# A change to a kernel

A Trainium2 kernel in Tile. Each change is traced through the code before it is run; then its result is given, and at the end why.

## The inputs

From the reference program:

~~~python
D_MODEL = 2048
BATCH = 1
SEQ = 256
DEPTH = 2
N_A = DEPTH // 2
N_B = DEPTH - N_A
MIX_W = D_MODEL
MEM_HEADS = 4
MEM_HEAD_DIM = 128
MEM_W = MEM_HEADS * MEM_HEAD_DIM
CHUNK = 128
G_HEADS = 12
G_DIM = 128
G_W = G_HEADS * G_DIM
MLA_HEADS = 12
NOPE_DIM = 128
ROPE_DIM = 64
V_DIM = 128
Q_RANK = 512
KV_RANK = 512
Q_BLOCK = 128
ROPE_THETA = 10000.0
D_FF = 5632
CONV_W = 3
EPS = 1e-6
kernel_name = "yoco_gmlp_mla_memxattn_convffn"
_drawn_inputs = setup_inputs
def setup_inputs(seed: int = 0) -> dict:
    key = jax.random.key(seed)
    ks = jax.random.split(key, 26)
    def nrm(k, shape, scale):
        return jax.random.normal(k, shape, jnp.float32) * scale
    def gain(k, shape):
        return 1.0 + 0.05 * jax.random.normal(k, shape, jnp.float32)
    D = D_MODEL
    return {
        "x": nrm(ks[0], (BATCH, SEQ, D), 1.0),
        "mem": nrm(ks[1], (BATCH, 256, D), 1.0),
        "positions": (jnp.arange(SEQ, dtype=jnp.int32)[None, :]
                      + jax.random.randint(ks[2], (BATCH, 1), 0, 1024, dtype=jnp.int32)),
        "g_mix": gain(ks[3], (DEPTH, D)),
        "g_ffn": gain(ks[4], (DEPTH, D)),
        "g_final": gain(ks[5], (D,)),
        "w_in_a": nrm(ks[6], (N_A, D, 2 * G_W + MEM_W), D ** -0.5),
        "g_v": gain(ks[7], (N_A, G_W)),
        "w_sp": nrm(ks[8], (N_A, G_HEADS, CHUNK, CHUNK), CHUNK ** -0.5),
        "b_sp": 1.0 + 0.1 * jax.random.normal(ks[9], (N_A, G_HEADS, CHUNK), jnp.float32),
        "g_kv": gain(ks[10], (D,)),
        "w_kv_a": nrm(ks[11], (D, KV_RANK + ROPE_DIM), D ** -0.5),
        "g_kv_lat": gain(ks[12], (KV_RANK,)),
        "w_in_b": nrm(ks[13], (N_B, D, Q_RANK + MEM_W), D ** -0.5),
        "g_q_lat": gain(ks[14], (N_B, Q_RANK)),
        "w_uq": nrm(ks[15], (N_B, Q_RANK, MLA_HEADS * (NOPE_DIM + ROPE_DIM)), Q_RANK ** -0.5),
        "w_uk": nrm(ks[16], (N_B, KV_RANK, MLA_HEADS, NOPE_DIM), KV_RANK ** -0.5),
        "w_uv": nrm(ks[17], (N_B, KV_RANK, MLA_HEADS, V_DIM), KV_RANK ** -0.5),
        "g_mem": gain(ks[18], (DEPTH, D)),
        "w_mem_kv": nrm(ks[19], (DEPTH, D, 2 * MEM_W), D ** -0.5),
        "w_out": nrm(ks[20], (DEPTH, MIX_W, D), MIX_W ** -0.5),
        "w_ffn_up": nrm(ks[21], (DEPTH, D, 2 * D_FF), D ** -0.5),
        "conv_w": nrm(ks[22], (DEPTH, CONV_W, 2 * D_FF), CONV_W ** -0.5),
        "conv_b": nrm(ks[23], (DEPTH, 2 * D_FF), 0.01),
        "w_ffn_down": nrm(ks[24], (DEPTH, D_FF, D), D_FF ** -0.5),
    }
def setup_inputs(seed=0):
    import zlib
    import numpy as np
    out = dict(_drawn_inputs(seed))
    spreads = {}
    factors = {'g_v': 3.061,
     'g_kv': 5.241,
     'g_kv_lat': 5.228,
     'g_q_lat': 8.0,
     'g_mem': 8.0,
     'conv_b': 6.249}
    for name, (base, spread) in spreads.items():
        noise = np.random.default_rng([zlib.crc32(name.encode()), seed]).standard_normal(out[name].shape)
        drawn = base * np.exp(spread * noise) if base else spread * noise
        out[name] = __import__('jax').numpy.asarray(drawn.astype(out[name].dtype))
    for name, factor in factors.items():
        out[name] = (out[name] * factor).astype(out[name].dtype)
    return out
~~~

## The kernel

This version passes the check below. Parts that the changes do not touch are left out, as marked.

~~~python
import math
from contextlib import ExitStack, nullcontext
import concourse.bass as bass
import concourse.tile as tile
from concourse import mybir
from concourse.masks import make_identity
F32 = mybir.dt.float32
F32R = mybir.dt.float32r
I32 = mybir.dt.int32
BF16 = mybir.dt.bfloat16
AF = mybir.ActivationFunctionType
ALU = mybir.AluOpType
AX = mybir.AxisListType
P = 128
D = 2048
S = 256
NB = D // P
GH = 12
GW = GH * 128
MH = 4
MW = 512
FF = 5632
FB = FF // P
QR = 512
KR = 512
ROPE = 64
HALF = ROPE // 2
THETA = 10000.0
EPS = 1e-6
# ... lines 30 to 38 stand in the diff
        e = math.floor(math.log2(rest)) if rest > 0 else 0
        q = 2.0 ** (e - bits + 1)
        p = math.floor(rest / q) * q
        pieces.append(p)
        rest -= p
        if rest <= 0:
            break
    return pieces
def two_pi_pieces(scale, bits, count):
    from fractions import Fraction
    digits = Fraction(
        "6.283185307179586476925286766559005768394338798750211641949889184615632812572417997256069650684234136"
    ) * Fraction(scale)
    out = []
    rest = digits
    for _ in range(count):
        e = 0
        while Fraction(2) ** (e + 1) <= rest:
            e += 1
        while Fraction(2) ** e > rest:
            e -= 1
        q = Fraction(2) ** (e - bits + 1)
        p = (rest // q) * q
        out.append(float(p))
        rest -= p
    return out
class Pending(list):
    def some(self):
        for f in self.pop(0) if self else ():
            f()
    def ask(self, steps, counts):
        for n in counts:
            self.append(steps[:n])
            steps = steps[n:]
        assert not steps
class Turn:
    def __init__(self, nc, p, small, n):
        self.nc, self.p, self.n = nc, p, n
        self.small = small.rearrange("p (b n c) -> p b n c", b=4, c=32)
    def squares(self, first, count):
        src = self.p[:, first * P : (first + count) * P].rearrange("p (n b c) -> p n b c", n=count, b=4)
        self.nc.vector.transpose(self.small[:, :, first : first + count, :].rearrange("p b n c -> p n b c"), src)
    def place(self, q, b):
        lanes = lambda i: slice(32 * i, 32 * i + 32)
        out = self.p[lanes(b)].rearrange("p (n q c) -> p n q c", n=self.n, q=4)[:, :, q, :]
        self.nc.sync.dma_start(out=out, in_=self.small[lanes(q), b])
    def places(self):
        return [lambda q=q, b=b: self.place(q, b) for q in range(4) for b in range(4)]
class Kernel:
    def __init__(self, ctx, tc, t, out):
# ... lines 89 to 91 left out
        self.pending = Pending()
# ... lines 93 to 97 left out
    def uid(self, s):
        self.n += 1
        return f"{s}_{self.n}"
# ... lines 101 to 104 left out
    def chunk(self, src, nk, ncol, gains=None, twice=False, place=PLACE):
        nc, n = self.nc, nk * ncol
        raw = self.wp.tile([P, 1024], F32, tag="raw", name=self.uid("raw"), bufs=4)
        hi = self.wp.tile([P, 1088], F32R, tag="whi", name=self.uid("whi"), bufs=4)
        lo = self.wp.tile([P, 1088], F32R, tag="wlo", name=self.uid("wlo"), bufs=4)
        hi, lo = (x[:, place : place + 1024] for x in (hi, lo))
        view = lambda x: x[:, :n].rearrange("p (k c) -> p k c", k=nk)
        nc.sync.dma_start(out=view(raw), in_=src)
        self.pending.some()
        if twice:
            both = hi[:, : 2 * n].rearrange("p (k o c) -> p k o c", o=2, c=ncol)
            for k in range(nk):
                r, h = view(raw)[:, k, :], both[:, k, 0, :]
                nc.scalar.activation(h, r, AF.Copy, scale=gains[k])
                nc.vector.scalar_tensor_tensor(both[:, k, 1, :], r, gains[k], h.bitcast(F32), ALU.mult, ALU.subtract)
            return hi[:, : 2 * n].rearrange("p (k c) -> p k c", k=nk)
        if gains is None:
            nc.scalar.activation(hi[:, :n], raw[:, :n], AF.Copy)
            nc.vector.tensor_tensor(lo[:, :n], raw[:, :n], hi[:, :n].bitcast(F32), ALU.subtract)
        else:
            for k in range(nk):
                s = slice(k * ncol, (k + 1) * ncol)
                nc.scalar.activation(hi[:, s], raw[:, s], AF.Copy, scale=gains[k])
                nc.vector.scalar_tensor_tensor(lo[:, s], raw[:, s], gains[k], hi[:, s].bitcast(F32), ALU.mult, ALU.subtract)
        return view(hi), view(lo)
    def both_halves(self, src, gain):
        nc = self.nc
        raw = self.wp.tile([P, 1024], F32, tag="raw", name=self.uid("raw"), bufs=4)
        hi = self.wp.tile([P, 1088], F32R, tag="whi", name=self.uid("whi"), bufs=4)
        lo = self.wp.tile([P, 1088], F32R, tag="wlo", name=self.uid("wlo"), bufs=4)
        raw = raw.rearrange("p (o c) -> p o c", o=2)
        hi, lo = (x[:, : 2 * (512 + PLACE)].rearrange("p (o c) -> p o c", o=2)[:, :, :512] for x in (hi, lo))
        src = src.rearrange("p k (o c) -> p (k o) c", o=2)
        def load(o, engine=nc.sync, c=slice(0, 512)):
            engine.dma_start(out=raw[:, o, c], in_=src[:, o, c])
        def parts(o, c=slice(0, 512)):
            nc.scalar.activation(hi[:, o, c], raw[:, o, c], AF.Copy, scale=gain)
            nc.vector.scalar_tensor_tensor(lo[:, o, c], raw[:, o, c], gain, hi[:, o, c].bitcast(F32), ALU.mult, ALU.subtract)
# ... lines 143 to 146 left out
    def mm_fm(self, jobs):
        mm = self.nc.tensor.matmul
        for acc, wh, wl, x, first, last in jobs:
            mm(acc, wh, x[:, :S], start=first, stop=False)
            mm(acc, wh, x[:, S:], start=False, stop=False)
        for acc, wh, wl, x, first, last in jobs:
            mm(acc, wl, x[:, :S], start=False, stop=last)
    def gemm_fm(self, src, kbs, nblk, rhs, evict, nk=2, gain=None, hooks={}):
        banks = [self.psum() for _ in range(nblk // 2)]
        accs = [bank[:, i * S : (i + 1) * S] for bank in banks for i in range(2)]
        chunks = list(range(0, len(kbs), nk))
        for c0 in range(0, len(chunks), 2):
            jobs = []
            for c in chunks[c0 : c0 + 2]:
                g = None if gain is None else [gain(kbs[c + i]) for i in range(nk)]
                hi, lo = self.chunk(src(kbs[c], nk), nk, nblk * P, g)
                for b in range(nblk):
                    cols = slice(b * P, (b + 1) * P)
                    for i in range(nk):
                        kk = c + i
                        first = kk == 0 and b % 2 == 0
                        jobs.append((accs[b], hi[:, i, cols], lo[:, i, cols], rhs(kbs[kk]), first, kk == len(kbs) - 1 and b % 2 == 1))
            self.mm_fm(jobs)
            for c in range(c0, min(c0 + 2, len(chunks))):
                for f in hooks.get(c, ()):
                    f()
        for b, bank in enumerate(banks):
            evict(2 * b, bank.rearrange("p (b s) -> p b s", b=2))
    def mm_tm(self, acc, x, tb, wh, wl, first, last):
        mm = self.nc.tensor.matmul
        xh, xl = x[:, tb * P : (tb + 1) * P], x[:, S + tb * P : S + (tb + 1) * P]
        mm(acc, xh, wh, start=first, stop=False)
        mm(acc, xh, wl, start=False, stop=False)
        mm(acc, xl, wh, start=False, stop=last)
    def gemm_tm(self, src, nkb, ncol, lhs, evict, nk=2, gain=None, hooks={}, late=0):
        accs = [self.psum() for _ in range(3 if late else 2)]
        nch = nkb // nk
        order = lambda *engines: self.tc.manual_schedule(engines=set(engines)) if late else nullcontext()
        ET = mybir.EngineType
        def half(c, tb, hi, lo):
            for i in range(nk):
                k = c * nk + i
                self.mm_tm(accs[tb][:, :ncol], lhs(k), tb, hi[:, i, :], lo[:, i, :], k == 0, k == nkb - 1)
        def columns(c, hi, lo, h):
            s = slice(h * S, (h + 1) * S)
            for i in range(nk):
                k = c * nk + i
                self.mm_tm(accs[1 + h][:, :S], lhs(k), 1, hi[:, i, s], lo[:, i, s], k == 0, k == nkb - 1)
        kept = []
        with order(ET.PE):
            for c in range(nch):
                g = None if gain is None else [gain(c * nk + i) for i in range(nk)]
                hi, lo = self.chunk(src(c * nk, nk), nk, ncol, g, place=0)
                half(c, 0, hi, lo)
# ... lines 201 to 203 left out
                elif not late:
                    half(c, 1, hi, lo)
                else:
                    kept.append((c, hi, lo))
                for f in hooks.get(c, ()):
                    f()
            with order(ET.DVE, ET.Activation):
                if late:
                    evict(0, accs[0])
                    for h in range(2):
                        for c, hi, lo in kept:
                            columns(c, hi, lo, h)
                        evict(1 + h, accs[1 + h])
                else:
                    for tb in range(2):
                        evict(tb, accs[tb])
    def raw_load(self, src):
        raw = self.wp.tile([P, 1024], F32, tag="raw", name=self.uid("raw"), bufs=4)
        self.nc.sync.dma_start(out=raw.rearrange("p (k c) -> p k c", k=2), in_=src)
        self.pending.some()
        return raw
    def weight_parts(self, raw):
        nc, n = self.nc, raw.shape[-1]
        hi, lo = (self.wp.tile([P, 1088], F32R, tag=tag, name=self.uid(tag), bufs=4)[:, :n] for tag in ("whi", "wlo"))
        nc.scalar.activation(hi, raw, AF.Copy)
        nc.vector.tensor_tensor(lo, raw, hi.bitcast(F32), ALU.subtract)
        view = lambda x: x.rearrange("p (k c) -> p k c", c=512)
        return view(hi), view(lo)
    def block_sums(self, pool, fp, hv):
        nc = self.nc
        sums = self.tmp(fp, [P, 2, S], "c", 3).rearrange("p a (b s) -> p (a b) s", b=2)
        a11, a21, a12, a22 = hv[:, 0, :P], hv[:, 0, P:], hv[:, 1, :P], hv[:, 1, P:]
        for i, (x, y, op) in enumerate(
            ((a21, a22, ALU.add), (sums[:, 0, :], a11, ALU.subtract), (a11, a21, ALU.subtract), (a12, sums[:, 1, :], ALU.subtract))
        ):
            nc.vector.tensor_tensor(sums[:, i, :], x, y, op)
        s7 = self.tmp(pool, [P, 2, 4, P], "s7", len(SEVEN), F32R)
        nc.scalar.activation(s7[:, 0], sums, AF.Copy)
        nc.vector.tensor_tensor(s7[:, 1], sums, s7[:, 0].bitcast(F32), ALU.subtract)
        return s7
    def three(self, acc, x, w, start=False, stop=False):
        mm = self.nc.tensor.matmul
        (xh, xl), (wh, wl) = x, w
        mm(acc, xh, wh, start=start, stop=False)
        mm(acc, xh, wl, start=False, stop=False)
        mm(acc, xl, wh, start=False, stop=stop)
    def gemm_seven(self, dn, passes, h, s7, total, fresh, pool, raw7):
        nc = self.nc
# ... lines 252 to 263 stand in the diff
            if not seven(i):
                blocks[i] = [self.raw_load(src(i, c)) for c in range(2)]
                return
            raw = blocks[i] = raw7()
            row = lambda j: self.rows(dn, half * 1024, 1024)(2 * m + j, 1).rearrange("p k (c n) -> p (k c) n", c=2)
            nc.sync.dma_start(out=raw[:, 0:2, :], in_=row(0))
            for c in range(2):
                nc.sync.dma_start(out=raw[:, 3 - c, :], in_=row(1)[:, c, :])
# ... lines 272 to 283 stand in the diff
                raws = [raws[:, 0, :], flat(raws[:, 2:4, :])] + [flat(t) for t in early.pop(i)]
# ... lines 285 to 291 stand in the diff
            half, m = steps[i]
            parts = ready.pop(i)
            pick = lambda w, j: (w[0][:, j, :], w[1][:, j, :])
            if begins[i]:
                for key in ((0, 0), (0, 1), (1, 0), (1, 1)):
                    out[key] = self.psum()
            if not seven(i):
                for c in range(2):
                    for tb in range(2):
                        for j in range(2):
                            first, last = begins[i] and j == 0, ends[i] and j == 1
                            self.three(out[tb, c], block(2 * m + j, tb), pick(parts[c], j), first, last)
                return
            first, last = i == heavy[half][0], i == heavy[half][-1]
            if first:
                for key in (1, 5, 6, 7):
                    side[key] = self.psum()
# ... lines 309 to 322 stand in the diff
        def combined(half, p):
            to = {(tb, c): place(half, tb, c) for tb in range(2) for c in range(2)}
            small = lambda tag: self.tmp(pool, [P, 2, S], tag, 2).rearrange("p a s -> p (a s)")
            t = {}
            def first():
                t[1] = to[0, 0] if fresh else small("a")
                nc.scalar.activation(t[1], p[1], AF.Copy)
                t[6] = small("a")
                add(t[6], t[1], p[6])
            def row():
                t[5] = to[0, 1] if fresh else small("hv")
                add(t[5], t[6], p[5])
            def column():
                t[7] = to[1, 0] if fresh else small("hv")
                add(t[7], t[6], p[7])
# ... lines 338 to 366 stand in the diff
        nc = self.nc
        nc.scalar.activation(hl[:, :S], x, AF.Copy)
        nc.vector.tensor_tensor(hl[:, S:], x, hl[:, :S].bitcast(F32), ALU.subtract)
    def split_pair(self, hl, x):
        nc = self.nc
        nc.scalar.activation(hl[:, :, :S], x, AF.Copy)
        nc.vector.tensor_tensor(hl[:, :, S:], x, hl[:, :, :S].bitcast(F32), ALU.subtract)
    def split_gain(self, hl, x, g):
        nc = self.nc
        nc.scalar.activation(hl[:, :S], x, AF.Copy, scale=g)
        nc.vector.scalar_tensor_tensor(hl[:, S:], x, g, hl[:, :S].bitcast(F32), ALU.mult, ALU.subtract)
    def rstd(self, out, sums, n, pool, tag):
        nc = self.nc
        shape = list(out.shape)
        v = self.tmp(pool, shape, tag + "v", 1)
        r = self.tmp(pool, shape, tag + "r", 1)
        q = self.tmp(pool, shape, tag + "q", 1)
        nc.vector.tensor_scalar(v, sums, 1.0 / n, EPS, ALU.mult, ALU.add)
# ... lines 385 to 388 left out
        nc.vector.scalar_tensor_tensor(out, q, 1.5, r, ALU.add, ALU.mult)
# ... lines 390 to 392 left out
        acc = self.constant_product(self.ones_r, hl)
        self.rstd(out, acc, n, self.cp, "rb")
    def constant_product(self, left, hl):
        acc = self.psum()[:, :S]
# ... lines 397 to 399 left out
    def square_add(self, ssum, x, first, pool):
# ... lines 401 to 403 left out
        if first:
            nc.gpsimd.tensor_tensor(ssum, q[:, 0, :], q[:, 1, :], ALU.add)
        else:
            for i in range(2):
                nc.gpsimd.tensor_tensor(ssum, ssum, q[:, i, :], ALU.add)
# ... lines 409 to 423 left out
    def masks(self):
# ... lines 425 to 434 left out
        for h in range(2):
            nc.vector.tensor_tensor(self.fold[:, h * ROPE : (h + 1) * ROPE], i2[:, 0, :], i2[:, 1, :], ALU.add)
        self.mask = cp.tile([P, 3 * P], F32, name="mask")
        nc.gpsimd.memset(self.mask, 0.0)
        for o in (0, 2 * P):
            part = self.mask[:, o : o + P]
            nc.gpsimd.affine_select(
                out=part, in_=part, compare_op=ALU.is_ge, fill=-1e30, base=0, pattern=[[-1, P]], channel_multiplier=1
# ... lines 443 to 449 left out
    def rope_tables(self, la):
# ... lines 451 to 454 left out
        for i, v in enumerate(INV_FREQ):
# ... lines 456 to 466 left out
        pos, k = (self.tmp(la, [P, 2, S], "u", 2) for _ in range(2))
# ... lines 468 to 472 left out
        for scale, pieces in ((4096.0, two_pi_pieces(4096, 7, 9)), (1.0, two_pi_pieces(1, 10, 5))):
            nc.vector.tensor_scalar(k, ang, 1.0 / (2 * math.pi * scale), magic, ALU.mult, ALU.add)
            nc.vector.tensor_scalar(k, k, magic, None, ALU.subtract)
            for p in pieces:
                nc.vector.scalar_tensor_tensor(ang, k, -p, ang, ALU.mult, ALU.add)
# ... lines 478 to 483 left out
        nc.vector.tensor_scalar(self.cosT, k, -2.0, 1.0, ALU.mult, ALU.add)
        nc.vector.tensor_scalar(self.sinT, sn, sign, None, ALU.mult)
    def squares(self, total, x, h, pool):
        nc = self.nc
        x = x[:, 4 * h : 4 * h + 4, :]
        if h == 0:
            nc.scalar.activation(total, x, AF.Square)
# ... lines 491 to 493 left out
        nc.vector.tensor_tensor(total, total, sq, ALU.add)
    def both_sums(self, total, pool):
        nc = self.nc
        ssum = self.tmp(pool, [P, S], "ssum0", 2)
        nc.vector.tensor_tensor(total[:, 0:2], total[:, 0:2], total[:, 2:4], ALU.add)
        nc.vector.tensor_tensor(ssum, total[:, 0, :], total[:, 1, :], ALU.add)
        acc = self.psum()
        for tb in range(2):
# ... lines 502 to 511 left out
        for tb in range(2):
# ... lines 513 to 525 left out
    def start(self):
# ... lines 527 to 534 left out
        with tc.tile_pool(name="st", bufs=1) as st:
            self.gp = st
            first = st.tile([P, NG + NB * S], F32, name="memT")
            self.gT = first[:, :NG]
            mT = first[:, NG:].rearrange("p (k s) -> p k s", k=NB)
# ... lines 540 to 543 left out
            def mem(k, n, engine=nc.sync):
                cols = slice(NG + k * S if k else 0, NG + (k + n) * S)
                engine.dma_start(out=first[:, cols], in_=t["mem"][:, cols])
# ... lines 547 to 552 left out
            call = lambda f, *a: lambda: f(*a)
            sums = lambda x, parts, *hs: [call(self.squares, parts, x, h, st) for h in hs]
            kept = {}
            def ask(name, parts):
                kept[name] = self.both_sums(parts, st)
# ... lines 558 to 570 left out
            def ev(l, tb, acc):
                nc.scalar.activation(self.mv[l][:, tb, :], acc, AF.Copy, scale=mrt[:, tb : tb + 1])
# ... lines 573 to 575 left out
            banks = [self.psum() for _ in range(4)]
            accs = [bank[:, i * S : (i + 1) * S] for bank in banks[:2] for i in range(2)]
            hooks = {
                3: sums(mT, mparts, 0) + [self.keep_gains], 7: sums(mT, mparts, 1), 8: [call(load, 0)], 10: [call(load, 1)],
                11: sums(mT, mparts, 2), 12: [call(load, 2)], 14: [call(load, 3)], 15: sums(mT, mparts, 3) + [call(ask, "m", mparts)],
# ... lines 581 to 596 left out
            for k in range(NB):
                wload, parts, hi, lo = ahead[k] if k < 4 else weights(k)
                if k == 0:
                    nc.scalar.activation(xparts[:, 0, 0:1], self.ones[:, 0:1], AF.Copy)
# ... lines 601 to 605 left out
                else:
# ... lines 607 to 610 left out
                    order = (1, 0) if k < 3 else (whole,)
                    if k < 4:
                        self.split(mhl[:, k, :], mT[:, k, :])
                    elif k % 2 == 0:
                        self.split_pair(mhl[:, k : k + 2, :], mT[:, k : k + 2, :])
                    for o in order:
                        parts(o)
                cols = lambda x, b: x[:, 1, b * P : (b + 1) * P]
                self.mm_fm([(accs[b], cols(hi, b), cols(lo, b), m(k), k == 0 and b % 2 == 0, k == NB - 1 and b % 2 == 1) for b in range(4)])
# ... lines 620 to 625 left out
                for f in hooks.get(k, ()):
                    f()
            late = []
            hooks = (
                {
                    0: [self.masks, call(columns, "m", mrt)],
                    1: [call(rows, "m", mrb)],
                    2: [lambda: [ev(0, tb, banks[2 + tb]) for tb in range(2)], lambda: [ek(0, 2 * b, pair(banks[b])) for b in range(2)]],
                    **{3 + i: [call(operand, i)] for i in range(5)},
                },
                {
                    0: [lambda: [f() for f in late], call(operand, 5)], 1: [call(operand, 6)] + sums(self.x, xparts, 0), 2: [call(operand, 7)] + sums(self.x, xparts, 1),
                    3: sums(self.x, xparts, 2), 4: sums(self.x, xparts, 3), 5: [call(ask, "x", xparts), call(key_parts, 0)],
                    6: [lambda: nc.sync.dma_start(out=self.cT, in_=t["conv"]), call(columns, "x", self.rt)],
                    7: [call(rows, "x", self.rb), call(key_parts, 2)],
# ... lines 641 to 643 left out
            self.gemm_fm(self.rows(w[1], MW, MW), list(range(NB)), MH, m, lambda b, acc: late.append(call(ek, 1, b, acc)), gain=g, hooks=hooks[0])
            self.gemm_tm(self.rows(w[1], 0, MW), NB, MW, m, lambda tb, acc: ev(1, tb, acc), gain=g, hooks=hooks[1])
    def memory_scores(self, l, h, q, pool, p):
        nc = self.nc
        acc = self.psum()
# ... lines 649 to 667 left out
        for sb in range(2):
            nc.scalar.activation(p[:, sb], p[:, sb], AF.Copy, scale=den[:, sb : sb + 1])
# ... lines 670 to 675 left out
    def add_residual(self, j, acc):
        x = self.x[:, j : j + 2, :]
        self.nc.vector.tensor_tensor(x, acc, x, ALU.add)
# ... lines 679 to 690 left out
                self.split_gain(self.xhl(j + i, 1)[:, 0, :], x[:, i, :], gain(j + i))
        self.square_add(self.ssum, x, j == 0, self.mb)
    def w_out(self, l, hl, order, hooks={}):
        self.new_hl()
        def group(g):
            def evict(b, acc):
                self.add_residual(4 * g + b, acc)
                self.next_operand(4 * g + b, lambda j: self.gain("g_ffn", l * NB + j))
            self.gemm_fm(self.rows(self.t["w_out"][l], g * 512, 512), order, 4, lambda k: hl[:, k, :], evict, hooks=hooks if g == 0 else {})
        for g in range(4):
            group(g)
    def ffn(self, l, sums, total, fresh, raw7, after=None, hooks={}, tokens=None):
        nc, t = self.nc, self.t
        rb = self.tmp(self.cp, [P, S], "rbc", 2)
        xhl, ssum = self.xhl, self.ssum
# ... lines 706 to 712 stand in the diff
                h = self.ap.tile([P, NB, 512], F32R, tag="big", name=self.uid("h"))
                def conv(b, acc):
                    a = self.tmp(fp, [P, 2, S], "a", 2)
                    self.scaled(a, acc, rb)
                    c = self.tmp(fp, [P, 2, S], "c", 3)
                    for i in range(2):
                        w = lambda j: self.cT[:, l, j, b + i : b + i + 1]
                        nc.scalar.activation(c[:, i, :], a[:, i, :], AF.Identity, scale=w(2), bias=w(3))
                        for j in (1, 0):
                            o = c[:, i, 2 - j :]
                            nc.vector.scalar_tensor_tensor(o, a[:, i, : S - 2 + j], w(j), o, ALU.mult, ALU.add)
                    return c
                for g in range(g0, g0 + ng):
                    gate = self.tmp(fp, [P, 4, S], "gate", 2)
                    def eg(b, acc):
                        c = conv(4 * g + b, acc)
                        nc.scalar.activation(gate[:, b : b + 2, :], c, AF.Silu)
                    def ev(b, acc):
                        c = conv(FB + 4 * g + b, acc)
                        hv = self.tmp(fp, [P, 2, S], "hv", 2)
# ... lines 733 to 743 stand in the diff
                if last and l == 0:
# ... lines 745 to 755 stand in the diff
                for j in range(0 if tokens is None else 2, 4):
                    src = self.rows(dn, j * 512, 512)
                    if tokens is not None:
                        self.gemm_tm(
                            src, 4 * ng, 512, lambda k: h[:, k, :], lambda tb, acc: tokens(j, tb, acc, last), late=3 if last and j == 3 else 0
                        )
                        continue
                    def ed(b, acc):
                        self.add_residual(4 * j + b, acc)
                        if last:
                            after(4 * j + b)
                    self.gemm_fm(src, list(range(4 * ng)), 4, lambda k: h[:, k, :], ed)
                g0 += ng
    def layer_a(self):
        nc, t, tc = self.nc, self.t, self.tc
# ... lines 771 to 773 left out
        with ExitStack() as ctx:
            la = ctx.enter_context(tc.tile_pool(name="la", bufs=1))
# ... lines 776 to 778 left out
            for c in range(3):
# ... lines 780 to 783 left out
                self.gemm_tm(self.rows(w, GW + c * 512, 512), NB, 512, x, evz, hooks=zhooks[c])
            vt = la.tile([P, 2], F32, name="vt")
            vr = la.tile([P, 2], F32, name="vr")
            nc.vector.tensor_reduce(vt, vs, AX.X, ALU.add)
# ... lines 788 to 798 left out
            def gates(g0):
                for g in range(g0, g0 + 3):
# ... lines 801 to 804 left out
                    for n in range(2):
                        nc.vector.scalar_tensor_tensor(
                            vn[:, n, cols], acc[:, n * P : (n + 1) * P], self.gain("g_v", g), bb[:, g, :], ALU.mult, ALU.add
# ... lines 808 to 812 left out
            hooks = {1: [spatial_weights], **{4 + i: [lambda i=i: gates(3 * i)] for i in range(4)}}
            self.gemm_fm(self.rows(w, 2 * GW, MW), ks, MH, x, eq, hooks=hooks)
            hl = self.ap.tile([P, NB, 512], F32R, tag="big", name=self.uid("mainhl"))
            pm, small = (self.tmp(la, [P, MH * 512], tag, 1) for tag in ("turned", "square"))
            turned = Turn(nc, pm, small, 4 * MH)
# ... lines 818 to 824 left out
            for c in range(3):
# ... lines 826 to 834 left out
                if c == 1:
                    self.pending.ask(turned.places(), [0] * 6 + [2] * 8)
                with tc.manual_schedule(engines={mybir.EngineType.SP}) if c else nullcontext():
                    self.gemm_fm(self.rows(w, c * 512, 512), ks, 4, x, eu, hooks=mhooks[c])
            self.w_out(0, hl, [12, 13, 14, 15] + list(range(12)))
    def layer_b(self):
# ... lines 841 to 849 left out
        with tc.tile_pool(name="lb", bufs=1) as lb:
# ... lines 851 to 855 left out
            lt = ctx.enter_context(tc.tile_pool(name="lt", bufs=1))
            def latent(name):
                lat = lt.tile([P, 4, S], F32, name=name)
                sums = lt.tile([P, S], F32, name=name + "s")
                def evict(b, acc):
                    self.scaled(lat[:, b : b + 2, :], acc, rb)
                    self.square_add(sums, lat[:, b : b + 2, :], b == 0, self.mb)
                def finish(dst, n, gain):
                    r = self.tmp(lt, [P, S], "lr", 2)
                    self.rstd_bc(r, sums, n)
# ... lines 866 to 869 left out
            def rotate(a):
# ... lines 871 to 875 left out
                tt(r, r, other, ALU.add)
                return r
            ek, fk = latent("ck")
            self.gemm_fm(self.rows(wkv, 0, KR), ks, 4, x, ek, gain=gk, hooks={3: [lambda: self.rstd_bc(rb, ssum, D)]})
            eq, fq = latent("ql")
            self.gemm_fm(self.rows(w, 0, QR), ks, 4, x, eq, gain=gm, hooks={4: [lambda: fk(chl, KR, "g_kv_lat")]})
# ... lines 882 to 889 left out
            def rotary_key():
# ... lines 891 to 893 left out
                nc.scalar.activation(krs[:, 0, :], r, AF.Copy)
# ... lines 895 to 897 left out
            hooks = {2: [rotary_key], 5: [lambda: fq(qhl, QR, "g_q_lat")]}
            self.gemm_fm(self.rows(w, QR, MW), ks, MH, x, em, gain=gm, hooks=hooks)
# ... lines 900 to 905 left out
            def values(c):
                def ev(tb, acc):
                    cols = slice(c * 512, (c + 1) * 512)
                    if tb == 1:
                        nc.scalar.activation(v[:, cols], acc, AF.Copy)
                        return
                    nc.scalar.activation(vh[:, cols], acc, AF.Copy)
# ... lines 913 to 922 left out
            def queries(pr):
                banks = [self.psum() for _ in range(2)]
                accs = [banks[0][:, :S], banks[0][:, S:], banks[1][:, :S]]
                src = self.rows(wuq, pr * 2 * HD, 2 * HD)
                for c in range(0, 4, 2):
                    hi, lo = self.chunk(src(c, 2), 2, 2 * HD)
                    jobs = []
                    for j, a in enumerate(accs):
# ... lines 931 to 934 left out
                nc.scalar.activation(qn[pr], banks[0].rearrange("p (j s) -> p j s", j=2), AF.Copy)
                r = rotate(accs[2])
                qr[pr] = self.tmp(lp, [P, 2, S], "qr", 2, F32R)
                for j in range(2):
                    own, far = (slice(o * ROPE, (o + 1) * ROPE) for o in (j, 1 - j))
                    nc.scalar.activation(qr[pr][own, j, :], r[own, :], AF.Copy)
                    tt(qr[pr][far, j, :], r[own, :], qr[pr][own, j, :].bitcast(F32), ALU.subtract)
            def keys(pr):
                kn[pr] = self.tmp(lp, [P, 2, S], "kn", 2)
                def ev(b, acc):
                    nc.scalar.activation(kn[pr][:, b : b + 2, :], acc, AF.Copy)
                self.gemm_fm(self.rows(wuk, pr * 256, 256), list(range(4)), 2, lambda k: chl[:, k, :], ev, nk=4)
            def scores(h):
                pr, j = divmod(h, 2)
                sc = self.psum()
                part = (slice(0, P), slice(P, 3 * P))
                for qb in range(2):
                    n = P * (qb + 1)
                    o = sc[:, part[qb]]
# ... lines 954 to 960 left out
                for qb in range(2):
                    nc.vector.tensor_tensor_reduce(
                        p[:, part[qb]], sc[:, part[qb]], self.mask[:, part[qb]], 1.0, -3e38, ALU.add, ALU.max, mx[:, qb : qb + 1]
                    )
                nc.vector.tensor_scalar(mx, mx, -scale, None, ALU.mult)
                for qb in range(2):
                    nc.scalar.activation(
                        p[:, part[qb]], p[:, part[qb]], AF.Exp, bias=mx[:, qb : qb + 1], scale=scale, accum_out=den[:, qb : qb + 1]
                    )
                nc.vector.reciprocal(den, den)
                for qb in range(2):
                    nc.vector.tensor_scalar(p[:, part[qb]], p[:, part[qb]], den[:, qb : qb + 1], None, ALU.mult)
                pa[h] = p
            def turn(h):
                p = pa.pop(h)
# ... lines 976 to 980 left out
                nc.scalar.activation(late, acc[:, S : 3 * P], AF.Copy)
                pa[h] = hl, late
            def attend(h):
                pT, late = pa.pop(h)
# ... lines 985 to 992 left out
            memory = Turn(nc, pm, lp.tile([P, MH * 512], F32, name="small"), 4 * MH)
# ... lines 994 to 998 left out
            run = lambda fs: [f() for f in fs]
            with tc.manual_schedule(engines={mybir.EngineType.SP}):
                for i in range(GH // 2):
                    queries(i)
                    keys(i)
                    if i >= 2:
                        run(each(turn, 2 * i - 4, 2 * i - 3))
                    if i in (2, 4):
                        values(i // 2)
                    if i >= 1:
                        run(each(scores, 2 * i - 2, 2 * i - 1))
                    if i >= 2:
                        run(each(attend, 2 * i - 4, 2 * i - 3))
# ... lines 1012 to 1015 left out
                run(each(scores, 10, 11) + each(turn, 8, 9))
                self.pending.ask(memory.places(), [2, 2, 3, 3, 3, 3])
                hooks = {0: each(attend, 8, 9) + each(turn, 10, 11), 2: each(attend, 10, 11), 4: each(mout, *range(MH))}
                self.w_out(1, hl, list(range(NB)), hooks)
            ctx.close()
    def first_ffn(self):
        nc, tc = self.nc, self.tc
        with tc.tile_pool(name="sums", bufs=1) as sp:
            total = sp.tile([P, 2, D], F32, name="total")
            small = {}
            turned = total.rearrange("p a d -> p (a d)").rearrange("p (j s) -> p j s", j=NB)
            def turn(a, i):
                if a == 0:
                    small[a, i] = self.tmp(sp, [P, 1024], "s7", len(SEVEN))
                elif i == 0:
                    both = self.tmp(sp, [P, 2, 1024], "raw7", 1)
                    small[1, 0], small[1, 1] = both[:, 0, :], both[:, 1, :]
                src = total[:, a, 1024 * i : 1024 * (i + 1)]
                tc.keep_in_program_order(nc.vector.transpose(small[a, i], src))
            def place(a, i, q, b):
                lanes = lambda k: slice(32 * k, 32 * k + 32)
# ... lines 1037 to 1051 stand in the diff
            self.ffn(0, sp, total, True, lambda: self.tmp(sp, [P, 4, 512], "raw7", 1), after=lambda j: self.next_operand(j, None), hooks=hooks)
    def run(self):
        nc, tc, t = self.nc, self.tc, self.t
        self.constants()
        with tc.tile_pool(name="mb", bufs=1) as self.mb:
            with tc.tile_pool(name="mk", bufs=1) as self.mk:
                ET = mybir.EngineType
                with tc.manual_schedule(engines={ET.PE, ET.Activation, ET.DVE, ET.SP}):
                    self.start()
                self.layer_a()
            self.first_ffn()
            self.layer_b()
        with tc.tile_pool(name="fin", bufs=1) as fin, tc.tile_pool(name="sums", bufs=1) as sums_pool:
            xt = fin.tile([P, 2, D], F32, name="xt")
            sums = fin.tile([P, 2, 5], F32, name="fsums")
            r = fin.tile([P, 2], F32, name="froot")
            half = fin.tile([P, 1], F32, name="fexp")
            nc.gpsimd.memset(half, -0.5)
            slot = lambda: self.tmp(fin, [P, NB * S], "slot", 1)
            small = slot().rearrange("p (b a j c) -> p b a j c", b=4, a=2, j=NB)
# ... lines 1072 to 1075 left out
            def turn(j, a):
                src = self.x[:, j : j + 8, a * P : (a + 1) * P].rearrange("p j (b c) -> p j b c", b=4)
                dst = small[:, :, a, j : j + 8, :].rearrange("p b j c -> p j b c")
                tc.keep_in_program_order(nc.vector.transpose(dst, src))
            def place(q, b):
                lanes = lambda i: slice(32 * i, 32 * i + 32)
                out = xt[lanes(b)].rearrange("p a d -> p (a d)").rearrange("p (j q c) -> p j q c", j=2 * NB, q=4)[:, :, q, :]
                tc.keep_in_program_order(nc.sync.dma_start(out=out, in_=small[lanes(q), b].rearrange("p a j c -> p (a j) c")))
            one = lambda x, tb: x[:, tb : tb + 1]
            def add(tb, c, acc, n, last, scaled=True):
                o = xt[:, tb, c]
                if acc is not None:
                    nc.vector.tensor_tensor(o, acc, o, ALU.add)
                if not last:
                    return
                junk = self.tmp(fin, [P, 512], "fjunk", 2)[:, : c.stop - c.start]
                nc.vector.tensor_tensor_reduce(
                    junk, o, o, 1.0 / D, EPS if n == 0 else sums[:, tb, n - 1 : n], ALU.mult, ALU.add, sums[:, tb, n : n + 1]
                )
                if scaled:
                    nc.vector.tensor_tensor(o, o, gb[0][:, c], ALU.mult)
            def root(tb, n):
                nc.gpsimd.tensor_tensor(one(r, tb), sums[:, tb, n : n + 1], half, ALU.pow)
            def both(tb, c):
                y = xt[:, tb, c]
                nc.vector.scalar_tensor_tensor(y, y, one(r, tb), gb[0][:, c], ALU.mult, ALU.mult)
            def scale(tb, c):
                y = xt[:, tb, c]
                nc.vector.tensor_scalar(y, y, one(r, tb), None, ALU.mult)
            def scale_act(tb, c):
                y = xt[:, tb, c]
                nc.scalar.activation(y, y, AF.Copy, scale=one(r, tb))
            def store(engine, tb, c):
                engine.dma_start(out=self.out[0, tb * P : (tb + 1) * P, c], in_=xt[:, tb, c])
            def tokens(j, part, acc, last):
                c0 = j * 512
                if not (last and j == 3):
                    add(part, slice(c0, c0 + 512), acc, j, last)
                elif part == 0:
                    add(0, slice(1536, 2048), acc, 3, True, False)
# ... lines 1116 to 1121 left out
                elif part == 1:
                    add(1, slice(1536, 1792), acc[:, :S], 3, True)
                else:
                    add(1, slice(1792, 2048), acc[:, :S], 4, True, False)
# ... lines 1126 to 1135 left out
            call = lambda f, *a: lambda: f(*a)
            turns = {(0, 1): {2 * i: [call(turn, 8 * (i // 2), i % 2)] for i in range(4)}, (3, 1): {7: [gains]}}
            for i in range(16):
                n = 3 + i
                turns.setdefault((1 + n // 8, n // 4 % 2), {})[2 * (n % 4) + 1] = [call(place, i // 4, i % 4)]
            self.ffn(1, sums_pool, xt, False, lambda: gb[0][:, D:].rearrange("p (a n) -> p a n", a=4), hooks=turns, tokens=tokens)
INV_FREQ = [float(1.0 / (THETA ** (2.0 * i / ROPE))) for i in range(HALF)]
GAINS = (("g_mem", 32), ("g_mix", 32), ("g_ffn", 32), ("g_kv", 16), ("g_v", 12), ("g_kv_lat", 4), ("g_q_lat", 4))
NG = -(-sum(n for _, n in GAINS) // 16) * 16
_INS = ["g_final", "w_in_a", "b_sp", "w_kv_a", "w_in_b", "w_uq", "w_uk", "w_uv", "w_mem_kv", "w_out", "w_ffn_up", "w_ffn_down"]
def laid_out(inputs):
# ... lines 1147 to 1149 left out
    blocks = lambda v: v.reshape(-1, P).T
    for name in ("x", "mem"):
        out[name] = a[name][0].T.reshape(NB, P, S).transpose(1, 0, 2)
    gains = np.concatenate([blocks(a[name]) for name, _ in GAINS], axis=1)
# ... lines 1154 to 1165 left out
    return {name: np.ascontiguousarray(v) for name, v in out.items()}
def kernel(**inputs):
# ... lines 1168 to 1171 left out
    for name, a in laid_out(inputs).items():
# ... lines 1173 to 1175 left out
    with tile.TileContext(nc, schedule_with_timeline_sim=True) as tc, ExitStack() as ctx:
        Kernel(ctx, tc, t, out).run()
    r = run_bass_kernel_spmd(nc, [arrays], core_ids=[0])
    return r.results[0]["out_y"]
~~~

## The check

Each version is built for the chip and then run in the instruction-level simulator with its race detector on. The run must end, and the outputs must be finite and agree with the reference within bounds. A version can fail by a data race, a semaphore race, a deadlock, NaN or inf, wrong values, a read of memory that it has not written, or a refusal by the build. The simulator fills memory that was never written with NaN and refuses most reads of bytes that still belong to an earlier tile. Tile gives a tile its slot at its first write; tiles of one tag take their slots in the order in which the code first writes them, while other ready work may be reordered; a deadlock over slots is found when the kernel is built.

## Change 1, to the kernel above

~~~diff
--- before.py
+++ after.py
@@ -30,9 +30,9 @@
 FF_GROUPS = (4, 4, 3)
 PLACE = 19
 WARM = 7
-SEVEN = (3, 5)
-BOTH = ((0, 1, 2, 3, 4, 6, 5, 7),) * 2
-FIRST = ((0, 1, 2, 3, 4, 5),)
+SEVEN = (3, 5, 1)
+BOTH = ((0, 1, 2, 3, 4, 6, 5, 7), (3, 5)), ((0, 1, 2, 4, 3, 6, 7, 5), (1, 3, 5))
+FIRST = (((0, 1, 2, 3, 4, 5), (3,)),)
 def exact_pieces(value, bits, count):
     pieces, rest = [], value
     for _ in range(count):
@@ -252,12 +252,12 @@
         sub = lambda o, a, b: nc.vector.tensor_tensor(o, a, b, ALU.subtract)
         add = lambda o, a, b: nc.vector.tensor_tensor(o, a, b, ALU.add)
         ET = mybir.EngineType
-        steps = [(half, m) for half, order in enumerate(passes) for m in order]
+        steps = [(half, m) for half, (order, _) in enumerate(passes) for m in order]
         src = lambda i, c: self.rows(dn, (2 * steps[i][0] + c) * 512, 512)(2 * steps[i][1], 2)
-        seven = lambda i: i < len(steps) and steps[i][1] in s7
-        begins, ends = ([passes[half][at] == m for half, m in steps] for at in (0, -1))
+        seven = lambda i: i < len(steps) and steps[i][1] in passes[steps[i][0]][1]
+        begins, ends = ([passes[half][0][at] == m for half, m in steps] for at in (0, -1))
         heavy = [[i for i in range(len(steps)) if steps[i][0] == half and seven(i)] for half in range(len(passes))]
-        blocks, early, ready, later = {}, {}, {}, []
+        blocks, early, ready = {}, {}, {}
         out, side = {}, {}
         def load(i):
             half, m = steps[i]
@@ -272,12 +272,11 @@
         def differences(i):
             raw = blocks[i]
             early[i] = t13, t24 = [self.tmp(pool, [P, 4, S], "gate", 2).rearrange("p (a b) s -> p a (b s)", a=2) for _ in range(2)]
-            sub(t13, raw[:, 1:3, :], raw[:, 0:2, :])
-            yield
-            sub(t24[:, 0, :], raw[:, 2, :], t13[:, 0, :])
-            sub(t24[:, 1, :], raw[:, 3, :], t24[:, 0, :])
-            yield
-        def prepare(i, beside=iter(())):
+            def second():
+                sub(t24[:, 0, :], raw[:, 2, :], t13[:, 0, :])
+                sub(t24[:, 1, :], raw[:, 3, :], t24[:, 0, :])
+            return [lambda: sub(t13, raw[:, 1:3, :], raw[:, 0:2, :]), second]
+        def prepare(i, beside):
             raws = blocks.pop(i)
             if seven(i):
                 flat = lambda x: x.rearrange("p a s -> p (a s)")
@@ -285,7 +284,8 @@
             ready[i] = []
             for w in raws:
                 ready[i].append(self.weight_parts(w))
-                next(beside, None)
+                if beside:
+                    beside.pop(0)()
         def block(k, tb):
             return tuple(h[:, k, o + tb * P : o + tb * P + P] for o in (0, S))
         def products(i):
@@ -309,14 +309,12 @@
             s = [(s7[m][:, 0, j, :], s7[m][:, 1, j, :]) for j in range(4)]
             b11, b2, t13, t24 = parts
             self.three(side[1], block(2 * m, 0), pick(b11, 0), first, last)
-            self.three(out[0, 0], block(2 * m + 1, 0), pick(b2, 1))
-            self.three(out[0, 1], s[3], pick(b2, 0))
+            self.three(out[0, 0], block(2 * m + 1, 0), pick(b2, 1), False, ends[i])
+            self.three(out[0, 1], s[3], pick(b2, 0), False, ends[i])
             self.three(side[5], s[0], pick(t13, 0), first, last)
             self.three(side[7], s[2], pick(t13, 1), first, last)
+            self.three(out[1, 0], block(2 * m + 1, 1), pick(t24, 1), False, ends[i])
             self.three(side[6], s[1], pick(t24, 0), first, last)
-            self.three(out[1, 0], block(2 * m + 1, 1), pick(t24, 1))
-            if last:
-                later.extend(combined(half, dict(side)))
         def place(half, tb, c):
             c0 = (2 * half + c) * 512
             return total[:, tb, c0 : c0 + 512]
@@ -338,29 +336,43 @@
             def corner():
                 t[0] = to[1, 1] if fresh else t[6]
                 add(t[0], t[5], p[7])
-            todo = [first, row, column, corner]
-            if not fresh:
-                todo += [lambda k=k, at=at: add(to[at], to[at], t[k]) for k, at in ((1, (0, 0)), (5, (0, 1)), (7, (1, 0)), (0, (1, 1)))]
-            return todo
+            adds = [lambda k=k, at=at: add(to[at], to[at], t[k]) for k, at in ((1, (0, 0)), (5, (0, 1)), (7, (1, 0)), (0, (1, 1)))]
+            return [first, row, column, corner], [] if fresh else adds
         def collected(half, accs):
-            return [lambda at=at, acc=acc: add(place(half, *at), place(half, *at), acc) for at, acc in accs.items()]
+            order = ((0, 0), (0, 1), (1, 0), (1, 1))
+            return [lambda at=at, acc=accs[at]: add(place(half, *at), place(half, *at), acc) for at in order]
+        run = lambda fs: [f() for f in fs]
+        now, outs, sums, rest = [], [], [], []
         with self.tc.manual_schedule(engines={ET.PE, ET.Activation, ET.DVE, ET.SP}):
             load(0)
             load(1)
-            prepare(0)
+            prepare(0, [])
             for i in range(len(steps)):
+                half = steps[i][0]
                 if i + 2 < len(steps):
                     load(i + 2)
                 if i + 1 < len(steps):
-                    prepare(i + 1, differences(i + 2) if seven(i + 2) else iter(()))
-                now, later[:] = later[:4], later[4:]
+                    beside = differences(i + 2) if seven(i + 2) else []
+                    if outs:
+                        beside, outs = outs, []
+                    elif now:
+                        beside, now = [lambda fs=now: run(fs)] + beside, []
+                    prepare(i + 1, beside)
+                    run(beside)
+                    if half and i >= heavy[half][1]:
+                        run(sums[:2])
+                        sums = sums[2:]
                 products(i)
-                for f in now:
-                    f()
+                if i == heavy[half][-1]:
+                    now, adds = combined(half, dict(side))
+                    run(sums)
+                    sums = adds
                 if ends[i]:
-                    later.extend(collected(steps[i][0], dict(out)))
-            for f in later:
-                f()
+                    outs = collected(half, dict(out))
+            if seven(i):
+                run([outs.pop(3), outs.pop(0)])
+            rest = outs + now + sums
+        return rest
     def scaled(self, out, acc, r):
         self.nc.vector.tensor_tensor(out, acc, r.rearrange("p (o s) -> p o s", o=1).to_broadcast([P, 2, S]), ALU.mult)
     def split(self, hl, x):
@@ -706,7 +718,7 @@
         first = {3: [lambda: self.rstd_bc(rb, ssum, D)]}
         up, down = t["w_ffn_up"][l], t["w_ffn_down"][l]
         with self.tc.tile_pool(name=self.uid("ff"), bufs=1) as fp:
-            g0 = 0
+            g0, rest = 0, []
             for part, ng in enumerate(FF_GROUPS):
                 last = part == len(FF_GROUPS) - 1
                 s7 = {}
@@ -733,11 +745,14 @@
                         nc.vector.tensor_tensor(hv, gate[:, b : b + 2, :], c, ALU.mult)
                         j = 4 * (g - g0) + b
                         self.split_pair(h[:, j : j + 2, :], hv)
-                        if j // 2 in (SEVEN if not last else () if l == 0 else SEVEN[:1]):
+                        if j // 2 in (SEVEN if not last else () if l == 0 else FIRST[0][1]):
                             s7[j // 2] = self.block_sums(sums, fp, hv)
                     ks = list(range(NB))
                     pinned = self.tc.manual_schedule(engines={mybir.EngineType.SP}) if fresh and last else nullcontext()
-                    extra = [hooks.get((g, i), {}) for i in range(2)]
+                    extra = [dict(hooks.get((g, i), {})) for i in range(2)]
+                    for c in range(len(rest) // 2):
+                        extra[0][c] = rest[2 * c : 2 * c + 2] + extra[0].get(c, [])
+                    rest = []
                     with pinned:
                         self.gemm_fm(self.rows(up, g * 512, 512), ks, 4, lambda k: xhl(k, 1)[:, 0, :], eg, hooks=first if g == 0 else extra[0])
                         self.gemm_fm(self.rows(up, FF + g * 512, 512), ks, 4, lambda k: xhl(k, 1)[:, 0, :], ev, hooks=extra[1])
@@ -745,11 +760,12 @@
                     self.new_hl()
                 dn = down[g0 * 512 : (g0 + ng) * 512]
                 if not last:
-                    self.gemm_seven(dn, BOTH, h, s7, total, fresh and part == 0, fp, raw7)
+                    rest = self.gemm_seven(dn, BOTH, h, s7, total, fresh and part == 0, fp, raw7)
                     g0 += ng
                     continue
                 if tokens is not None:
-                    self.gemm_seven(dn, FIRST, h, s7, total, False, fp, raw7)
+                    for f in self.gemm_seven(dn, FIRST, h, s7, total, False, fp, raw7):
+                        f()
                     for j in range(2):
                         for tb in range(2):
                             tokens(j, tb, None, last)
@@ -1037,15 +1053,16 @@
                 c0 = a * P + 32 * b
                 src = small[a, i][lanes(b)].rearrange("p (j q c) -> p j q c", q=4, c=32)[:, :, q, :]
                 nc.sync.dma_start(out=turned[lanes(q), 8 * i : 8 * i + 8, c0 : c0 + 32], in_=src)
-            def ask():
-                order = [(a, i, q, b) for i in range(2) for a in range(2) for q in range(4) for b in range(4)]
-                self.pending.ask([call(place, *at) for at in order], [2] * 32)
+            def ask(i):
+                order = [(a, i, q, b) for a in range(2) for q in range(4) for b in range(4)]
+                self.pending.ask([call(place, *at) for at in order], [2] * 16)
             def add(j):
                 x = self.x[:, j : j + 4, :]
                 tc.keep_in_program_order(nc.vector.tensor_tensor(x, x, turned[:, j : j + 4, :], ALU.add))
             call = lambda f, *a: lambda: f(*a)
             hooks = {
-                (8, 0): {**{2 * i: [call(turn, i // 2, i % 2)] for i in range(4)}, 7: [ask]},
+                (8, 0): {0: [call(turn, 0, 0)], 4: [call(turn, 1, 0)], 7: [call(ask, 0)]},
+                (8, 1): {0: [call(turn, 0, 1)], 2: [call(turn, 1, 1)], 4: [call(ask, 1)]},
                 (10, 0): {2 * i: [call(add, 4 * i)] for i in (0, 1)},
                 (10, 1): {2 * i: [call(add, 4 * i)] for i in (2, 3)},
             }
~~~

### Trace

**1. The hunks, in order.**
- Constants: `SEVEN` has three entries. `BOTH` and `FIRST` become (order, heavy) pairs. Tag "s7" gets 3 buffers.
- `gemm_seven` head: `steps`, `seven`, `begins` and `heavy` read the pairs, and `later` is gone.
- `differences`/`prepare`: generators become lists of closures. Tags "gate", "whi" and "wlo" are touched.
- `products`: three `out` banks get `ends[i]` as stop, and the (1, 0) product moves above `side[6]`.
- `combined`/`collected`: split into reads of side banks, adds, and adds of out banks.
- The main loop: `now`, `outs`, `sums`, `rest`, with a new tail that returns work.
- `ffn`: `rest` goes into the hooks of the next up GEMM. In layer 1's last part it runs at once.
- `first_ffn`: the transposes are spread over (8, 0) and (8, 1), and `ask` takes an index.

**2. Indices.** `BOTH` unpacks to ((0,1,2,3,4,6,5,7), (3,5)) and ((0,1,2,4,3,6,7,5), (1,3,5)). Half 0 is i = 0..7, heavy at i = 3 and 6, ending at i = 7 (m = 7, light). Half 1 is i = 8..15, heavy at i = 9 (m = 1), 12 (m = 3) and 15 (m = 5). Its last step is both heavy and an end. `FIRST` is one pass of six steps, heavy at i = 3, ending light. `s7` holds keys 1, 3, 5 from `j // 2 in SEVEN`, so every heavy step finds its sums.

**3. Do the differences exist when `prepare` pops them?** `differences(9)` is made at i = 7. There `now` is full, so `beside` becomes `[run(now)] + beside`, and nothing is lost. At i = 8, `outs` replaces `beside`, but `seven(10)` is false (m = 2). `differences(12)` is made at i = 10 and `differences(15)` at i = 13, with `outs` and `now` empty. `run(beside)` flushes the rest. `early.pop(i)` always finds its entry.

**4. Slots of "whi"/"wlo" (4) against PSUM at the half boundary.** At i = 8, `prepare(9, outs)` needs four slots while step 8 holds two. The third weight part therefore waits for `products(8)`, and on DVE the third and fourth `outs` stand behind it. Could `products(8)` need those outs first? It takes four new banks, and the four side banks were read by `now` during `prepare(8)`. Slots come from the free pool, so those serve. `products(9)` takes its four side banks after all `outs` have been issued. No cycle appears from the printed lines; the body of `psum()` is left out.

**5. Raw buffers.** `raw7` has one buffer. Loads 9, 12 and 15 are issued at i = 7, 10 and 13. The earlier contents are last read in `prepare` of steps 6, 9 and 12, at i = 5, 8 and 11. Each load follows the last read of its predecessor.

**6. Stop flags.** Heavy steps write only (0,0), (0,1) and (1,0), so with a heavy end `out[1, 1]` never gets stop; its last matmul is at i = 14, with `last` false. The Trainium skill's page "PSUM — Partial Sum Buffer" gives `last_mm` no observable effect and permits a synchronised read in mid-group. On the chip this does no harm.

**7. Half 0 on the fresh call.** For layer 0, part 0, `fresh and part == 0` is true. `total` comes from `sp.tile([P, 2, D], F32, name="total")`, and no line of `first_ffn` writes it before `self.ffn`. On this path the first writer is `combined`, through `t[1] = to[0, 0] if fresh`, then `to[0, 1]`, `to[1, 0]`, `to[1, 1]`. These are overwrites, not accumulations. `collected` is different: `add(place(half, *at), place(half, *at), acc)` reads `total`.

So `combined` must come before `collected` within a half. In half 0, `combined` is made at i = 6 and runs in `prepare(8, ...)` at i = 7. `outs` is made at the end of i = 7 and runs at i = 8. Columns 0..1023 are written before they are read.

**8. Does half 1 keep the same order?** At i = 15, `i == heavy[half][-1]` holds, so `now, adds = combined(half, dict(side))` only builds closures. `run(sums)` runs older adds, which are empty when fresh. Then `ends[15]` gives `outs = collected(half, dict(out))`, four closures in the order (0,0), (0,1), (1,0), (1,1). No further trip runs `now`. After the loop i is still 15:

`if seven(i): run([outs.pop(3), outs.pop(0)])`

The first of these executes `add(place(1, 1, 1), place(1, 1, 1), out[1, 1])`. `c0 = (2 * 1 + 1) * 512 = 1536`, so it reads `total[:, 1, 1536:2048]`. The second reads `total[:, 0, 1024:1536]`.

Who wrote those columns on the fresh call? Half 0 wrote only columns 0..1023. The half-1 writers, `first` to `corner`, are still unrun in `now`. No memset of `total` is printed, and `turn`, `place` and the layer-0 adds that touch `total` are hooks of groups 8 and 10, long after part 0 (groups 0 to 3). The suspicion stands: both reads take bytes of `total` that nothing has written.

**9. What follows in `rest`.** `rest = outs + now + sums` puts the remaining two collected adds, (0,1) and (1,0), ahead of `now` as well. Hook 0 of the next gate GEMM runs both, on `total[:, 0, 1536:2048]` and `total[:, 1, 1024:1536]`, equally unwritten. Hooks 1 and 2 then run `first`, `row`, `column`, `corner`. With fresh, each overwrites its corner of half 1: `nc.scalar.activation(t[1], p[1], AF.Copy)` replaces (0,0), and `add(t[5], t[6], p[5])` replaces (0,1).

The light products of half 1 would therefore be lost even if the unwritten bytes held zeros. On later calls `fresh` is false; `combined` then goes through small tiles and only adds to `total`, so the order does not matter there.

**10. Would reordering by Tile repair it?** The add and the later overwrites touch the same bytes, so program order is kept as a dependency. DVE is also in the `manual_schedule` set for the tail adds. Every schedule meets the read first.

**11. Remaining places.** At the end of a part, six banks are still held (two out, four side). The following `gemm_fm` takes two, which the popped outs release, so eight suffice. `rest` has 6 or 10 entries, placed at hooks 0..2 or 0..4 of eight chunks, before the evictions that use "a" and "hv". In `first_ffn`, `ask(0)` queues 32 placements after `turn(0, 0)` and `turn(1, 0)`, and `ask(1)` does so after the second pair. "s7" grows by one 4 KiB buffer; the full space total cannot be formed from the printed lines.

**12. Weighing.** The stop flag of step 6 should be harmless, and no deadlock was found. The certain fault is step 8: on the fresh call, half 1's collected sums read `total` before `combined` has written it. The simulator should meet that read in layer 0, part 0. It would see NaN fill or an earlier tile's bytes there, before any wrong value reaches the output. The lost products of step 9 would give wrong values if the read went unnoticed. The forecast is a failure by a read of unwritten memory.

Verdict before the run: it reads memory that it has not written, or goes out of bounds (chance of passing: 3 in 100).

### Result

The version read memory that it had not written, or went out of bounds.

~~~text
RuntimeError: Attempt to read data for sbuf tensor total_3871 (id: 455) accessed memory that's potentially conflicting with
  - vn_1093 (line 792, 
~~~

## Trying a fix

Step 8 found it: `total_3871` still covers bytes of the earlier tile `vn_1093` (message cut there) when the popped adds read half 1. Fresh calls need `now` first. Likewise `ask(0)` lets placements overwrite `total[:, 0, 1024:]` before `turn(0, 1)` reads it; that turn must precede `ask(0)`.

~~~diff
--- before.py
+++ after.py
@@ -371,4 +371,7 @@
                     outs = collected(half, dict(out))
             if seven(i):
+                if fresh:
+                    run(now)
+                    now = []
                 run([outs.pop(3), outs.pop(0)])
             rest = outs + now + sums
@@ -1062,6 +1065,6 @@
             call = lambda f, *a: lambda: f(*a)
             hooks = {
-                (8, 0): {0: [call(turn, 0, 0)], 4: [call(turn, 1, 0)], 7: [call(ask, 0)]},
-                (8, 1): {0: [call(turn, 0, 1)], 2: [call(turn, 1, 1)], 4: [call(ask, 1)]},
+                (8, 0): {0: [call(turn, 0, 0)], 4: [call(turn, 1, 0)], 6: [call(turn, 0, 1)], 7: [call(ask, 0)]},
+                (8, 1): {2: [call(turn, 1, 1)], 4: [call(ask, 1)]},
                 (10, 0): {2 * i: [call(add, 4 * i)] for i in (0, 1)},
                 (10, 1): {2 * i: [call(add, 4 * i)] for i in (2, 3)},
~~~

Combined sums now write all four corners of half 1 before any collected add. The placements with `i` 0 overwrite only `total[:, 0, :]`, by then fully transposed; those with `i` 1 follow `turn(1, 1)`. The deferred adds end at hook 4, before the moved turn at hook 6, and "s7" has three buffers. No buffer is added. The remaining risks are the missing stop on `out[1, 1]` and some later fault the early stop hid. Chance of passing: 82 in 100.

The patched version stopped with an error in the simulator.

~~~text
RuntimeError: Attempt to read from psum tensor ps_832_6412 but that data is in the middle of an accumulation group. 
~~~

### A second try, on top of the first

The run shows no read of unwritten memory: the first fault is gone, and one it hid now shows. The message, cut after "accumulation group.", says `ps_832_6412` is read while its group is open. The bank is likely `out[1, 1]` of half 1, the only one whose group never closes. The second order of `BOTH` ends with m = 5, heavy, at i = 15. That step gives `ends[i]` to (0, 0), (0, 1) and (1, 0) only. The last matmul into (1, 1) is the light step i = 14, where `ends[14]` is false, so `last` is false. `outs.pop(3)` then reads it. Trace step 6 saw the missing stop and judged it harmless on the chip; the simulator refuses it. The repair must put the stop on that last light matmul; the side banks close on their own `last`.

~~~diff
--- before.py
+++ after.py
@@ -300,5 +300,6 @@
                     for tb in range(2):
                         for j in range(2):
-                            first, last = begins[i] and j == 0, ends[i] and j == 1
+                            final = ends[i] or (tb, c) == (1, 1) and seven(i + 1) and ends[i + 1]
+                            first, last = begins[i] and j == 0, final and j == 1
                             self.three(out[tb, c], block(2 * m + j, tb), pick(parts[c], j), first, last)
                 return
~~~

At i = 14, `seven(15)` and `ends[15]` hold, so the j = 1 product into `out[1, 1]` carries the stop, and step 15 never writes that bank. Its three other banks stop at step 15. `seven` tests the length before `ends[i + 1]` is indexed. Half 0 and `FIRST` end light and keep their flags, and no heavy end follows another heavy step. Values and buffers are unchanged; what remains is a later fault in the deferred work or the transposes. Chance of passing: 88 in 100.

The patched version passed the check.

The run confirms that the three edits together pass; the patched version was not run on a chip, and no run tested the moved turn alone. The patch cures the faults of order. The added stop satisfies the simulator and changes no value on a chip. Given up are the deferral of `now` on the fresh call, more than the two popped adds need, since `column` could wait as long as it still ran before the deferred add of (1, 0), and one transpose's place in (8, 1).

## Why change 1 failed

A fresh tile must be written before it is read; the stated check gives this rule. Before the change both halves ended on light m = 7, and `later` took `combined` before `collected`.

A second rule comes from the first try's run: the simulator refuses a read of PSUM data that is, as the message puts it, in the middle of an accumulation group, here one that has had no stop. The light end used to give it to all four `out` banks.

A third fault, which no run isolated, follows from the code: a region must be read by its transpose before a placement overwrites it. Before the change `ask` stood behind all four turns.

On a chip, by the code, stale bytes would be added to half 1 and `combined` would then overwrite the light products. The early placements would also corrupt what `turn(0, 1)` reads. The missing stop would do no harm there.

The trace in hindsight. Steps 8 to 10 decided it; the first message confirms the unwritten read of `total`.

Step 8 is false in one remark, "`turn`, `place` and the layer-0 adds ... are hooks": `place` runs through `self.pending.some()`, after `ask` in group 8.

Steps 6 and 12 judged the stop flag by the chip alone. The simulator applies a stricter rule, so the flag was a second way to fail the check, and the forecast of one certain fault was too narrow.

Step 11 listed `ask(0)` without testing it. At hook 7 of (8, 0), it lets the first two chunks of (8, 1) issue four placements before `turn(0, 1)`. On partitions 0 to 31 they write the first 128 columns of each of j = 0 to 7 of `turned`; those of j = 4 to 7 lie in flat columns 1024 to 2047, which that turn still has to read. This was mended in the first try and never run unmended.

Steps 4 and 11 rest on the unseen `psum()`, but all three versions reached the simulator, so no deadlock over slots was found and the space sufficed.

To carry over. When a schedule change lets a half end on a different kind of step, run the tail for the fresh call and check that the closure which overwrites an accumulator runs before any closure that adds to it. Check too that the last matmul into each bank still carries the stop. When work on an in-place transpose is split, check that no placement lands on columns a later turn still reads.
